# A change to a kernel

A Trainium2 kernel in Tile for eight cores. Each change is traced through the code before it is run; then its result is given, and at the end why.

## The inputs

From the reference program:

~~~python
D_MODEL = 1024
BATCH = 1
SEQ = 1024
DEPTH = 2
N_META = 16
ATT_HEAD_DIM = 64
ATT_HEADS = D_MODEL // ATT_HEAD_DIM
ATT_KV_HEADS = ATT_HEADS // 8
ATT_WIDTH = ATT_HEADS * ATT_HEAD_DIM
ATT_KV_WIDTH = ATT_KV_HEADS * ATT_HEAD_DIM
WINDOW = 128
ATT_BLOCK = 128
ROT_DIM = ATT_HEAD_DIM // 4
ROPE_THETA = 500000.0
M_HEADS = 4
M_V_DIM = D_MODEL // M_HEADS
M_QK_DIM = M_V_DIM // 2
M_WIDTH = M_HEADS * M_V_DIM
M_QK_WIDTH = M_HEADS * M_QK_DIM
CHUNK = 64
CONV_K = 4
MIX_WIDTH = ATT_WIDTH + M_WIDTH
SPLIT_SIZES = (ATT_WIDTH, ATT_KV_WIDTH, ATT_KV_WIDTH, ATT_WIDTH,
               M_QK_WIDTH, M_QK_WIDTH, M_WIDTH, M_HEADS, M_HEADS, M_WIDTH, M_WIDTH)
IN_WIDTH = sum(SPLIT_SIZES)
EPS = 1e-6
NEG = -1e30
kernel_name = "hymba_swa_sink_mlstm_hybrid"
_drawn_inputs = setup_float32
def setup_float32(seed: int = 0) -> dict:
    key = jax.random.key(0)
    ks = jax.random.split(key, 13)
    f32 = jnp.float32
    n = lambda k, shape, s: jax.random.normal(k, shape, f32) * s
    return {
        "x": n(ks[0], (BATCH, SEQ, D_MODEL), 1.0),
        "meta": n(ks[1], (N_META, D_MODEL), 1.0),
        "norm_g": 1.0 + n(ks[2], (DEPTH, D_MODEL), 0.02),
        "w_in": n(ks[3], (DEPTH, D_MODEL, IN_WIDTH), D_MODEL ** -0.5),
        "attn_q_norm_g": 1.0 + n(ks[4], (DEPTH, ATT_HEAD_DIM), 0.02),
        "attn_k_norm_g": 1.0 + n(ks[5], (DEPTH, ATT_HEAD_DIM), 0.02),
        "attn_sink": n(ks[6], (DEPTH, ATT_HEADS), 0.5),
        "mlstm_conv_w": n(ks[7], (DEPTH, CONV_K, 2 * M_QK_WIDTH), CONV_K ** -0.5),
        "mlstm_conv_b": n(ks[8], (DEPTH, 2 * M_QK_WIDTH), 0.02),
        "mlstm_b_i": n(ks[9], (DEPTH, M_HEADS), 0.1),
        "mlstm_b_f": jnp.linspace(3.0, 6.0, M_HEADS, dtype=f32)[None, :] + n(ks[10], (DEPTH, M_HEADS), 0.1),
        "mlstm_out_norm_g": 1.0 + n(ks[11], (DEPTH, M_WIDTH), 0.02),
        "w_out": n(ks[12], (DEPTH, MIX_WIDTH, D_MODEL), 0.5 * MIX_WIDTH ** -0.5),
    }
def setup_float32(seed=0):
    import zlib
    import numpy as np
    out = dict(_drawn_inputs(seed))
    spreads = {}
    factors = {'norm_g': 8.0,
     'attn_q_norm_g': 8.0,
     'attn_k_norm_g': 8.0,
     'attn_sink': 8.0,
     'mlstm_conv_b': 48.505,
     'mlstm_b_i': 64.0,
     'mlstm_out_norm_g': 8.0}
    for name, (base, spread) in spreads.items():
        noise = np.random.default_rng([zlib.crc32(name.encode()), seed]).standard_normal(out[name].shape)
        drawn = base * np.exp(spread * noise) if base else spread * noise
        out[name] = __import__('jax').numpy.asarray(drawn.astype(out[name].dtype))
    for name, factor in factors.items():
        out[name] = (out[name] * factor).astype(out[name].dtype)
    return out
def setup_inputs():
    return {k: jnp.asarray(v).astype(jnp.bfloat16) for k, v in setup_float32(0).items()}
~~~

## The kernel

This version passes the check below. Parts that the changes do not touch are left out, as marked.

~~~python
import math
import numpy as np
from concourse import mybir
import concourse.bass as bass
F = mybir.dt.float32
H = mybir.dt.float16
B = mybir.dt.bfloat16
U = mybir.dt.uint16
A = mybir.ActivationFunctionType
O = mybir.AluOpType
X = mybir.AxisListType.X
ET = mybir.EngineType
# ... lines 13 to 16 left out
NT = 9
WD = 273
FA, FB = 292, 258
GA, GB = 580, 514
GROUPS = ((0, 1, 2, 3, 4), (5, 6, 7, 8))
def input_shard_spec():
    return {}
def _consts():
# ... lines 25 to 27 left out
    mk = np.zeros((128, 2, WD), np.float32)
    mk[:, 0, 0:128], mk[:, 0, 128:256] = prev, own
    mk[:, 1, 16:144], mk[:, 1, 144:272] = prev, own
    mk0 = np.full((128, 2, WD), -1e30, np.float32)
    mk0[:, 0, 257:273] = own[:, 0:16]
    mk0[:, 1, 0:16] = own[:, 0:16]
    maskT = np.where(t[:, None] <= t[None, :], 1e30, -1e30).astype(np.float32)
# ... lines 35 to 38 left out
    rope = np.concatenate([c, c, -s, s], 1).astype(np.float32)
    rt = np.zeros((128, NT, 32), np.float32)
    rt[:16, 0] = rope[:16]
    for j in range(8):
        rt[:, j + 1] = rope[16 + 128 * j:16 + 128 * (j + 1)]
    oneh = np.zeros((8, 8), np.float32)
# ... lines 45 to 47 left out
    return mk, mk0, maskT, rt, oneh
def kernel(tc, ins, outs):
# ... lines 50 to 52 left out
    V, S, G, PE = nc.vector, nc.scalar, nc.gpsimd, nc.tensor
    D = nc.sync
    pid = nc.sync.partition_id()
    hp = pid // 2
    hf = pid % 2
    kvh = pid // 4
    mk_np, mk0_np, maskT_np, rt_np, oneh_np = _consts()
    def const(a, name, dt=None):
        return nc.inline_tensor(a.astype(dt) if dt else a, name=name)
    bf = ml_dtypes.bfloat16
    with tc.sbuf_pool(name="cst", bufs=1) as cp, tc.sbuf_pool(name="wk", bufs=2) as wp, \
            tc.psum_pool(name="ps", bufs=1) as pp:
        def ct(shape, dt, name):
            return cp.tile(shape, dt, name=name)
        def pa(shape, dt, name):
# ... lines 68 to 85 stand in the diff
        rcv = [ct([128, 8, FA], U, "rcvA"), ct([128, 8, FB], U, "rcvB")]
        wqk = rcv[0][:].rearrange("p a b -> p (a b)")[:, 0:1536].bitcast(B).rearrange("p (k c) -> p k c", k=8)
# ... lines 88 to 102 stand in the diff
                D.dma_start(Wo[l][:, 4 * q:4 * q + 4, :], wv[:, 4 * q:4 * q + 4, bass.ds(hf * 512, 512)])
        cw = ins["mlstm_conv_w"][:, :, :].rearrange("l t (s c) -> (l t) s c", s=2)
        cb = ins["mlstm_conv_b"][:, :].rearrange("l (s c) -> l s c", s=2)
        for s in range(2):
            D.dma_start(rows[16 + 8 * s:24 + 8 * s, :], cw[:, s, bass.ds(hp * 128, 128)])
        D.dma_start(rows[32:36, :], cb[:, :, bass.ds(hp * 128, 128)].rearrange("l s c -> (l s) c"))
# ... lines 109 to 138 stand in the diff
        V.tensor_copy(I16[:], Ibf[:])
        V.tensor_copy(I32[:], Ibf[:])
        ones = ct([128, 272], H, "ones")
        V.memset(ones[:], 1.0)
        onef = ct([128, 128], F, "onef")
        V.memset(onef[:], 1.0)
        neg = ct([128, 128], B, "neg")
# ... lines 146 to 150 left out
        shI = ct([16, 128], H, "shI")
        shJ = ct([16, 128], H, "shJ")
# ... lines 153 to 156 left out
        xT = ct([128, 8, 8, 128], B, "xT")
        xmT = ct([128, 8, 16], B, "xmT")
        Wlo = ct([128, 8, 192], H, "Wlo")
        W0h = W[0][:].bitcast(H)
        nxA = xn[:, 0:8 * GA].rearrange("p (r f) -> p r f", r=8)
        nxB = xn[:, 8 * GA:8 * (GA + GB)].rearrange("p (r f) -> p r f", r=8)
        nxv = (nxA.bitcast(H), nxB.bitcast(H))
        nxf = (nxA.bitcast(F), nxB.bitcast(F))
        kT = ct([128, 2, 1152], H, "kT")
        va = ct([128, NT, 64], H, "va")
        vm = ct([128, 128], H, "vm")
        xc = ct([128, 2, 1043], H, "xc")
        qk = ct([128, 2, 1040], H, "qk")
        vaug = ct([128, NT, 130], H, "vaug")
        qnb = [[ct([128, 7, 64], H, f"qn{l}{i}") for i in range(2)] for l in range(2)]
        C32 = ct([128, 129], F, "C32")
        C16 = ct([128, 129], H, "C16")
# ... lines 174 to 181 stand in the diff
        for i in range(2):
            G.memset(qnb[1][i][:], 0.0)
        def tn(j):
            return 16 if j == 0 else 128
# ... lines 186 to 249 stand in the diff
                for g in range(2):
                    for k in range(4):
                        PE.transpose(t[:, 4 * g + k, :], xo[:, g, 128 * k:128 * k + 128], Ibf[:])
                for k in range(4):
                    PE.transpose(m[:, k, :], xmo[:, 128 * k:128 * k + 128], Ibf[0:16, 0:16])
                S.copy(hT[:, :, 16:144], t[:, 0:4, :])
                S.copy(hT[:, :, 144:272], t[:, 4:8, :])
                S.copy(hT[:, :, 0:16], m[:])
            class Layer:
                pass
            def make(l):
                L = Layer()
                last = l == 1
                cc = 16.0 if last else 1.0
                Wx = W[1][:] if last else W0h
                gtk = wp.tile([128, 4, NT], F, name="gtk")
                rsT = wp.tile([128, 5, NT], F, name="rsT")
                rows_ = [None, None]
                carry = [None]
                st = {}
                def nl(j, k):
                    if not last:
                        return xmT[:, k, :] if j == 0 else xT[:, j - 1, k, :]
# ... lines 273 to 287 left out
                def scale(g):
                    js = GROUPS[g]
                    a, n = js[0], len(js)
                    if last:
                        v = nxf[g]
                        xi = 289 if g == 0 else 256
                        V.tensor_tensor(ssx[:, max(a, 1):a + n], v[:, 0::2, xi], v[:, 1::2, xi], O.add)
                        if g == 0:
                            V.tensor_tensor(ssx[:, 0:1], v[:, 0, 288:289], v[:, 1, 288:289], O.add)
                    ms = wp.tile([128, 8], F, name="ms")
                    r0 = wp.tile([128, 8], F, name="r0")
                    V.tensor_scalar(ms[:, 0:n], ssx[:, a:a + n], 1.0 / 1024, 1e-6, O.mult, O.add)
                    G.tensor_tensor(r0[:, 0:n], ms[:, 0:n], nhalf[:, 0:n], O.pow)
                    r16 = wp.tile([128, 8], H, name="r16")
                    V.tensor_scalar(r16[:, 0:n], r0[:, 0:n], cc, None, O.mult)
                    V.tensor_scalar(rsT[:, 0, a:a + n], r0[:, 0:n], cc, None, O.mult)
                    V.tensor_scalar(rsT[:, 1, a:a + n], r0[:, 0:n], cc / 2, None, O.mult)
                    V.tensor_scalar(rsT[:, 2, a:a + n], ms[:, 0:n], 1e-6 / cc ** 2, None, O.mult)
                    V.scalar_tensor_tensor(rsT[:, 3, a:a + n], ms[:, 0:n], 128.0 / cc, r0[:, 0:n], O.mult, O.mult)
                    V.tensor_scalar(rsT[:, 4, a:a + n], r0[:, 0:n], cc / 256, None, O.mult)
                    for js2 in ((0, 1, 2), (3, 4)) if g == 0 else (js,):
                        w = sum(tn(j) for j in js2)
                        b0 = c0(js2[0])
                        t = pb([128, 512], F, "rsb")
                        for j in js2:
                            o = c0(j) - b0
                            PE.matmul(t[:, o:o + tn(j)], r16[:, j - a:j - a + 1].to_broadcast([128, 128]), I16[:, 0:tn(j)], start=True, stop=True)
                        V.tensor_copy(rsB[:, b0:b0 + w], t[:, 0:w])
                def gates(g):
                    js = GROUPS[g]
                    a, n = js[0], len(js)
                    gp = pb([128, 5, 2], F, "gp")
                    for j in js:
                        for k in range(8):
                            PE.matmul(gp[0:tn(j), j - a, :], nl(j, k), Wif[l][:, k, :], start=k == 0, stop=k == 7)
                    if g == 0:
                        V.memset(gsb[:, 0, 0:1], -1e30)
                        V.memset(gsb[:, 1, 0:1], 60.0)
                        V.tensor_scalar(gsb[0:16, :, 0], gp[0:16, 0, :], rsT[0:16, 0, 0:1], None, O.mult)
                        V.tensor_tensor(gsb[:, :, 1:5], gp[:, 1:5, :].rearrange("p j s -> p s j"),
                                        rsT[:, 0, 1:5].unsqueeze(1).to_broadcast([128, 2, 4]), O.mult)
                    else:
# ... lines 330 to 335 stand in the diff
                        return wp.tile([128, n], dt, name=name, tag={"Mr": "nax", "aw": "xf"}.get(name, name), bufs=bufs)
                    xf = gt("xf")
                    V.tensor_scalar(xf[:], gr[:, 1, :], biff[:, l, 1:2], None, O.add)
                    nax = gt("nax")
                    V.scalar_tensor_tensor(nax[:], xf[:], -1.0, xf[:], O.mult, O.min)
                    S.activation(nax[:], nax[:], A.Exp)
                    S.activation(nax[:], nax[:], A.Ln, bias=1.0)
                    V.scalar_tensor_tensor(xf[:], xf[:], 0.0, nax[:], O.min, O.subtract)
                    Fc = gt("Fc")
                    V.tensor_tensor_scan(Fc[:], xf[:], zf[:], 0.0, O.add, O.add)
                    Gs = gt("Gs")
# ... lines 347 to 352 stand in the diff
                    gxs = wp.tile([1, 32], F, name="gxs", bufs=1)
                    V.tensor_copy(gxs[:], gx[0:1, 0:32])
                    rr = wp.tile([1, 128], F, name="rr")
                    V.memset(rr[:], 0.0)
                    init = 0.0
                    if g == 1:
                        V.tensor_copy(rr[0:1, 0:1], carry[0][0:1, 5:6])
# ... lines 360 to 365 stand in the diff
                    Mr = gt("Mr")
                    V.tensor_tensor_scan(Mr[:], Gs[:], Gs[:], rc[:, 0:1], O.max, O.max)
                    nM = gt("nM", bufs=2)
                    V.tensor_scalar(nM[:], Mr[:], -1.0, None, O.mult)
                    tk = wp.tile([128, 3, 128], F, name="tk", bufs=1)
                    G.tensor_scalar(tk[:, 0, :], Gs[:], LNLAM, None, O.add)
                    bw = gt("bw", 1)
                    V.tensor_scalar(bw[:], Mr[:, 127:128], -1.0, LNLAM, O.mult, O.add)
                    S.activation(tk[:, 1, :], Gs[:], A.Exp, bias=bw[:, 0:1])
                    V.tensor_tensor(Fc[:], nM[:], Fc[:], O.subtract)
                    V.tensor_scalar(Fc[:], Fc[:], THR, 80.0, O.add, O.min)
                    S.activation(tk[:, 2, :], Fc[:], A.Exp)
                    aw = gt("aw")
                    S.activation(aw[:], Mr[:], A.Exp, bias=rc[:, 0:1], scale=-1.0)
                    a16 = gt("a16", 128, H, 2)
# ... lines 381 to 386 stand in the diff
                    PE.matmul(gk[:, 3, :], onef[:], dd[:], start=True, stop=True)
                    V.tensor_copy(gtk[:, :, a:a + n], gk[:, :, 0:n])
                    rows_[g] = (nM, a16)
                def conv_in(p, s):
                    w = 272 if p == 0 else 256
                    b0 = c0(0 if p == 0 else 2 * p + 1)
                    z = pa([128, 272], F, "zcv")
# ... lines 394 to 401 left out
                def conv_out(p, s):
                    w = 272 if p == 0 else 256
                    b0 = c0(0 if p == 0 else 2 * p + 1)
                    z = pa([128, 272], F, "zcv2")
# ... lines 406 to 409 left out
                    S.activation(th[:, 0:w], z[:, 0:w], A.Tanh, scale=0.5)
                    V.scalar_tensor_tensor(qk[:, s, b0:b0 + w], th[:, 0:w], 1.0, z[:, 0:w], O.add, O.mult)
                def zq(j):
                    T = tn(j)
                    z = pa([128, 256], F, "zq")
                    for k in range(8):
                        PE.matmul(z[0:T, :], nl(j, k), Wx[:, k, 0:256], start=k == 0, stop=k == 7 and last, skip_group_check=True)
                        if not last:
                            PE.matmul(z[0:T, 0:192], nl(j, k), Wlo[:, k, :], start=False, stop=k == 7, skip_group_check=True)
                    z3 = z[0:T, 0:192].rearrange("p (h d) -> p h d", d=64)
                    sq = wp.tile([128, 3, 64], F, name="sqq", bufs=1)
                    S.activation(sq[0:T], z3, A.Square)
                    qg = wp.tile([128, 3, 64], F, name="qg")
                    V.tensor_tensor(qg[0:T], z3, gq2[0:T, l], O.mult)
                    S.activation(va[0:T, j, :], z[0:T, 192:256], A.Copy, scale=rsT[0:T, 0, j:j + 1])
# ... lines 425 to 427 left out
                    G.tensor_scalar(rs[0:T, 0:3], ss[0:T, 0:3], 1.0 / 64, rsT[0:T, 2, j:j + 1], O.mult, O.add)
                    rs2 = wp.tile([128, 4], F, name="rsq2")
                    G.tensor_tensor(rs2[0:T, 0:3], rs[0:T, 0:3], nhalf[0:T, 0:3], O.pow)
                    cosb = rope[0:T, j, 0:16].unsqueeze(1).to_broadcast([T, 3, 16])
                    ra = wp.tile([128, 3, 16], F, name="ra")
                    rb = wp.tile([128, 3, 16], F, name="rb2")
                    G.tensor_tensor(ra[0:T], qg[0:T, :, 0:16], cosb, O.mult)
# ... lines 435 to 440 stand in the diff
                        V.tensor_tensor(qn[0:T, 0:5:2, :], qg[0:T], rsb, O.mult)
                    else:
                        n32 = wp.tile([128, 3, 64], F, name="n32")
                        V.tensor_tensor(n32[0:T], qg[0:T], rsb, O.mult)
# ... lines 445 to 451 stand in the diff
                    for k in range(8):
                        PE.matmul(z[0:T, :], nl(j, k), Wx[:, k, 256:768], start=k == 0, stop=k == 7)
                    skip = last and j == 0
                    if not skip:
                        th = wp.tile([128, 384], F, name="thg")
                        S.activation(th[0:T], z[0:T, 0:384], A.Tanh, scale=rsT[0:T, 1, j:j + 1])
                    S.activation(vaug[0:T, j, 0:128], z[0:T, 384:512], A.Copy, scale=rsT[0:T, 0, j:j + 1])
                    if skip:
                        return
                    ga = wp.tile([128, 256], H, name="ga", bufs=3)
                    gmm = wp.tile([128, 128], H, name="gmm", bufs=4)
                    V.scalar_tensor_tensor(ga[0:T], th[0:T, 0:256], 1.0, z[0:T, 0:256], O.add, O.mult)
                    V.scalar_tensor_tensor(gmm[0:T], th[0:T, 256:384], 1.0, ga[0:T, 128:256], O.add, O.mult)
                    st[j].update(ga=ga, gm=gmm)
                def qkT(j):
                    T = tn(j)
                    qn = qnb[l][j % 2]
                    nt = 3 if last else 4
                    t = pb([128, 4, 128], H, "qkt")
                    for i in range(nt):
                        o = 2 * i if i < 3 else 5
                        PE.transpose(t[:, i, 0:T], qn[0:T, o:o + 2, :].rearrange("p h d -> p (h d)"), I16[0:T, 0:T])
                    qT = wp.tile([128, 2, 128], H, name="qT")
                    S.copy(qT[:, :, 0:T], t[:, 0:2, 0:T])
                    V.tensor_copy(kT[:, 0:nt - 2, 128 * j:128 * j + T], t[:, 2:nt, 0:T])
# ... lines 477 to 482 left out
                def scores(j):
# ... lines 484 to 490 left out
                        s = pp.tile([128, WD], F, name="S", tag="S", bufs=2)
# ... lines 492 to 509 left out
                def PT(j):
                    T = tn(j)
                    c = slice(c0(j), c0(j) + T)
                    t = pb([128, 6, 128], H, "pt")
                    if j < 8:
                        PE.transpose(t[0:T, 5, :], qk[:, 1, c], I16[:])
                        kw = wp.tile([128, 128], H, name="kw", bufs=3)
                        S.activation(kw[0:T], t[0:T, 5, :], A.Copy, scale=gtk[0:T, 1, j:j + 1])
                        st[j]["kw"] = kw
                    if last and j == 0:
                        return
                    P = st[j]["P"]
                    PE.transpose(t[:, 4, 0:T], P[0:T, 161:289], I16[0:T, 0:T])
                    pt = wp.tile([128, 5, 128], H, name="ptS")
                    if j > 0:
                        for i, o in enumerate((0, 128, 289, 417)):
                            PE.transpose(t[:, i, :], P[:, o:o + 128], I16[:])
                        V.tensor_copy(pt[:], t[:, 0:5, :])
                    else:
                        V.tensor_copy(pt[:, 4, 0:T], t[:, 4, 0:T])
                    st[j]["pt"] = pt
                def pv(j):
# ... lines 532 to 545 left out
                def ml1(j):
                    if last and j == 0:
                        return
                    T = tn(j)
                    c = slice(c0(j), c0(j) + T)
                    g = 0 if j < 5 else 1
                    nM, a16 = rows_[g]
                    i = j - 5 * g
                    m = pb([128, 3, 128], F, "m")
                    PE.matmul(m[0:T, 1, 0:T], I32[:, i:i + 1].to_broadcast([128, T]), nM[:, 0:T], start=True, stop=True)
                    PE.matmul(m[0:T, 0, 0:T], qk[:, 1, c], qk[:, 0, c], start=True, stop=True)
                    if j > 0:
                        PE.matmul(m[:, 2, 0:T], I16[:, i:i + 1].to_broadcast([128, 128]), a16[:, 0:T], start=True, stop=True)
                    ar = wp.tile([128, 128], F, name="ar")
                    V.scalar_tensor_tensor(ar[0:T, 0:T], m[0:T, 1, 0:T], gtk[0:T, 0, j:j + 1], maskT[0:T, 0:T], O.add, O.min)
                    S.activation(ar[0:T, 0:T], ar[0:T, 0:T], A.Exp)
                    es = wp.tile([128, 128], H, name="es")
                    V.tensor_tensor(es[0:T, 0:T], ar[0:T, 0:T], m[0:T, 0, 0:T], O.mult)
                    st[j]["es"] = es
                    if j > 0:
                        qa = wp.tile([128, 128], H, name="qa")
                        V.tensor_tensor(qa[:], qk[:, 0, c], m[:, 2, :], O.mult)
                        st[j]["qa"] = qa
                def ml2(j):
                    T = tn(j)
                    if not (last and j == 0):
# ... lines 572 to 580 left out
                        jk = wp.tile([128, 128], F, name="jk", bufs=1)
# ... lines 582 to 589 left out
                    if j < 8:
# ... lines 591 to 596 left out
                        G.tensor_copy(C16[:], C32[:])
                def yT(j):
                    if last and j == 0:
                        return
                    T = tn(j)
                    y = st[j]["y"]
                    t = pb([128, 2, 128], H, "yt")
                    for i in range(2):
                        PE.transpose(t[:, i, 0:T], y[0:T, i, :], I16[0:T, 0:T])
                    if j < 5:
                        v = snd[0][:].bitcast(H)[:, :, 0:288].rearrange("p s (c t) -> p s c t", c=2)
                    else:
                        v = snd[1][:].bitcast(H)[:, :, 0:256].rearrange("p s (c t) -> p s c t", c=2)
                    if j == 0:
                        for i in range(2):
                            V.tensor_copy(v[:, :, i, 0:16], t[:, i, 0:16].unsqueeze(1).to_broadcast([128, 8, 16]))
                    else:
                        a, o = (j - 1, 16) if j < 5 else (j - 5, 0)
                        for i in range(2):
                            V.tensor_copy(v[:, 2 * a + i, :, o:o + 128], t[:])
                def a2a(g):
                    tile_mesh_alltoall_device(tc, rcv[g][:], snd[g][:], replica_groups=RG, stream=f"a2a{l}{g}")
# ... lines 619 to 625 stand in the diff
                    V.tensor_tensor(ssum[:, :, 0:nt], rf[:, 0::2, q0:q0 + nt], rf[:, 1::2, q0:q0 + nt], O.add)
                    V.tensor_scalar(ssum[:, :, 0:nt], ssum[:, :, 0:nt], 1.0 / 256, 1e-6, O.mult, O.add)
# ... lines 628 to 633 stand in the diff
                    lo = xo_ if last else 0
                    for b in range(2):
                        rb = pa([128, 2, 144], F, "rbm")
                        for i in range(2):
                            hd = 2 * b + i
                            if lo < xo_:
                                PE.matmul(rb[:, i, 0:16], rsm[:, hd, 0:1].to_broadcast([128, 128]), I32[:, 0:16], start=True, stop=True)
                            PE.matmul(rb[:, i, xo_:wid], rsm[:, hd, nt - 1:nt].to_broadcast([128, 128]), I32[:], start=True, stop=True)
                        for i in range(2):
                            for q in range(2):
                                k = 4 * b + 2 * i + q
                                V.scalar_tensor_tensor(mix[:, k, lo:wid], rh[:, k, wid + lo:2 * wid], cols[:, 36 + 8 * l + k:37 + 8 * l + k],
# ... lines 646 to 654 stand in the diff
                        pay = wp.tile([128, GA if g == 0 else GB], U, name="pay", tag="pay", bufs=1)
                        sq = wp.tile([128, 4, 144], F, name="sqh", bufs=1)
                        ph = pay[:, 0:4 * nw].bitcast(H).rearrange("p (k t) -> p k t", k=4)
                        for b in range(2):
                            y = pa([128, 2, 144], F, "yo")
# ... lines 660 to 663 left out
                            hv = hT[:, 2 * b:2 * b + 2, hs]
                            V.scalar_tensor_tensor(hv, y[:, :, 0:nw], 64.0, hv, O.mult, O.add)
                            S.activation(sq[:, 2 * b:2 * b + 2, 0:nw], hv, A.Square)
                            V.tensor_tensor(ph[:, 2 * b:2 * b + 2, :], hv, gh[:, 2 * b:2 * b + 2].unsqueeze(2).to_broadcast([128, 2, nw]), O.mult)
                        ex[g] = (pay, sq)
# ... lines 669 to 674 stand in the diff
                        eo = xT[:].rearrange("p a k t -> p (a k t)")[:, 4096 * g:4096 * g + 4096].rearrange("p (r d) -> p r d", r=8)
                        tile_mesh_allgather_device(tc, eo, po[:], "R P F -> S P R F", replica_groups=RG, stream=f"ago{g}")
                        ov = outs[0][0, 512 * g:512 * g + 512, :].rearrange("(a p) (h d) -> p a h d", p=128, h=2)
                        ev = eo.rearrange("p (a h) d -> p a h d", h=2)
                        for h in range(2):
                            D.dma_start(ov[:, :, h, :], ev[:, :, h, :])
                def op_c(g):
                    pay, sq = ex[g]
                    n = 2 if g == 0 else 1
                    t = pb([128, 2], F, "ssh")
                    for i in range(n):
                        o = 16 * i if g == 0 else 0
                        for k in range(4):
                            PE.matmul(t[:, i:i + 1], sq[:, k, o:o + 128], onef[:, 0:1], start=k == 0, stop=k == 3)
                    q0 = 288 if g == 0 else 256
                    V.tensor_copy(pay[:].bitcast(F)[:, q0:q0 + n], t[:, 0:n])
                    dst = nxA if g == 0 else nxB
                    tile_mesh_allgather_device(tc, dst, pay[:], "R P F -> S P R F", replica_groups=RG, stream=f"agh{g}")
                def h_tok(g):
                    o = 16 if g == 0 else 144
                    t = pa([128, 4, 128], F, "ht")
# ... lines 696 to 721 stand in the diff
                    if i < NT:
# ... lines 723 to 768 stand in the diff
            L1.op_a(1)
            L1.op_b(1)
~~~

## The check

Each version is built for the chip and then run in the instruction-level simulator with its race detector on. The run must end, and the outputs must be finite and agree with the reference within bounds. A version can fail by a data race, a semaphore race, a deadlock, NaN or inf, wrong values, a read of memory that it has not written, or a refusal by the build. The simulator fills memory that was never written with NaN and refuses most reads of bytes that still belong to an earlier tile. Tile gives a tile its slot at its first write; tiles of one tag take their slots in the order in which the code first writes them, while other ready work may be reordered; a deadlock over slots is found when the kernel is built. The race detector takes semaphore waits and drains, with what follows from them, as order. Queue order serves between TensorE's matmuls and transposes, except in the row-tile case below; on another engine it does not order a compute instruction's write after an earlier compute instruction's read, whatever the distance. It also counts as data races, when nothing orders them, two engines on one PSUM bank and 32-partition quadrant, reads included; two matmuls from different row tiles of one tiling mode into one bank and quadrant; and two Pool instructions in which different Q7 cores both read or both write the same 16 partitions, the cores being counted from each operand's start partition. A wait on an engine's compute instruction covers its earlier compute instructions. Most reads of SBUF or PSUM bytes last written under another tensor's name are refused, padding included.

## Change 1, to the kernel above

~~~diff
--- before.py
+++ after.py
@@ -68,18 +68,20 @@
             return pp.tile(shape, dt, name=name, tag="A", bufs=3)
         def pb(shape, dt, name):
             return pp.tile(shape, dt, name=name, tag="B", bufs=3)
+        NR = 56
+        rows = ct([NR, 128], B, "rows")
         Ibf = ct([128, 128], B, "Ibf")
-        S.dma_start(Ibf[:], const(np.eye(128), "c_ibf", bf)[:, :])
         xm = ct([16, 1024], B, "xm")
-        S.dma_start(xm[:], ins["meta"][:, :])
         xn = ct([128, 8 * (GA + GB)], U, "xn")
         xtok = xn[:, 0:8192].bitcast(B).rearrange("p (j d) -> p j d", j=8)
-        NR = 56
-        rows = ct([NR, 128], B, "rows")
+        xd = ins["x"][0].rearrange("(j p) d -> p j d", p=128)
+        S.dma_start(Ibf[:], const(np.eye(128), "c_ibf", bf)[:, :])
+        S.dma_start(xtok[:, 0, :], xd[:, 0, :])
         S.dma_start(rows[0:16, :], ins["norm_g"][:, :].rearrange("l (k p) -> (l k) p", p=128))
-        for j in range(8):
-            S.dma_start(xtok[:, j, :], ins["x"][0, 128 * j:128 * j + 128, :])
         S.dma_start(rows[36:52, :], ins["mlstm_out_norm_g"][:, :].rearrange("l (k p) -> (l k) p", p=128))
+        S.dma_start(xm[:], ins["meta"][:, :])
+        for j, n in ((1, 1), (2, 2), (4, 2), (6, 2)):
+            S.dma_start(xtok[:, j:j + n, :], xd[:, j:j + n, :])
         W = [ct([128, 8, 1024], B, f"W{l}") for l in range(2)]
         Wif8 = [ct([128, 8, 8], B, f"Wif8{l}") for l in range(2)]
         snd = [ct([128, 8, FA], U, "sndA"), ct([128, 8, FB], U, "sndB")]
@@ -88,15 +90,16 @@
         sB = snd[1][:].rearrange("p a b -> p (a b)").bitcast(B)
         xo, xmo = sB[:, 0:1024].rearrange("p (g d) -> p g d", g=2), sB[0:16, 1024:1536]
         Wo = [ct([128, 16, 512], B, f"Wo{l}") for l in range(2)]
-        def load_w(l):
+        def load_w(l, part):
             wv = ins["w_in"][l].rearrange("(k p) c -> p k c", p=128)
-            D.dma_start(Wif8[l][:], wv[:, :, 4352:4360])
             for (o, n, d) in ((pid * 128, 128, 0), (1024 + kvh * 64, 64, 128), (1152 + kvh * 64, 64, 192),
                               (2304 + hp * 128, 128, 768), (2816 + hp * 128, 128, 896),
                               (1280 + pid * 128, 128, 256), (5384 + pid * 128, 128, 384),
-                              (4360 + pid * 128, 128, 512), (3328 + pid * 128, 128, 640)):
+                              (4360 + pid * 128, 128, 512), (3328 + pid * 128, 128, 640))[part]:
                 dst = wqk if l == 0 and d < 192 else W[l][:]
                 D.dma_start(dst[:, :, d:d + n], wv[:, :, bass.ds(o, n)])
+        def load_if(l):
+            D.dma_start(Wif8[l][:], ins["w_in"][l].rearrange("(k p) c -> p k c", p=128)[:, :, 4352:4360])
         def load_wo(l):
             wv = ins["w_out"][l].rearrange("(k p) c -> p k c", p=128)
             for q in range(4):
@@ -109,30 +112,31 @@
         D.dma_start(rows[52:56, :], ins["norm_g"][1, bass.ds(hf * 512, 512)].rearrange("(k p) -> k p", p=128))
         oneh = ct([128, 8], F, "oneh")
         D.dma_start(oneh[:], const(oneh_np, "c_oneh")[bass.ds(pid, 1), :].squeeze(0).partition_broadcast(128))
-        load_w(0)
-        gqk = ct([128, 2, 2, 64], B, "gqk")
-        S.dma_start(gqk[:, :, 0, :], ins["attn_q_norm_g"][:, :].partition_broadcast(128))
-        S.dma_start(gqk[:, :, 1, :], ins["attn_k_norm_g"][:, :].partition_broadcast(128))
-        rope = ct([128, NT, 32], F, "rope")
-        maskT = ct([128, 128], F, "maskT")
-        mk = ct([128, 2, 2, WD], B, "mk")
-        mk0 = ct([128, 2, WD], B, "mk0")
-        S.dma_start(rope[:], const(rt_np, "c_rope")[:, :, :])
-        S.dma_start(maskT[:], const(maskT_np, "c_maskT")[:, :])
-        mkd = const(mk_np, "c_mk", bf)
-        for l in range(2):
-            S.dma_start(mk[:, l], mkd[:, :, :])
-        S.dma_start(mk0[:], const(mk0_np, "c_mk0", bf)[:, :, :])
-        sinkb = ct([128, 2, 2], B, "sinkb")
-        D.dma_start(sinkb[:], ins["attn_sink"][:, bass.ds(pid * 2, 2)].partition_broadcast(128))
+        load_if(0)
+        load_w(0, slice(0, 4))
         bif = ct([128, 2, 2], B, "bif")
         D.dma_start(bif[:, :, 0:1], ins["mlstm_b_i"][:, bass.ds(hp, 1)].partition_broadcast(128))
         D.dma_start(bif[:, :, 1:2], ins["mlstm_b_f"][:, bass.ds(hp, 1)].partition_broadcast(128))
+        load_w(0, slice(4, 6))
+        gqk = ct([128, 2, 2, 64], B, "gqk")
+        D.dma_start(gqk[:, :, 0, :], ins["attn_q_norm_g"][:, :].partition_broadcast(128))
+        D.dma_start(gqk[:, :, 1, :], ins["attn_k_norm_g"][:, :].partition_broadcast(128))
+        rope = ct([128, NT, 32], F, "rope")
+        D.dma_start(rope[:], const(rt_np, "c_rope")[:, :, :])
+        load_w(0, slice(6, 9))
+        maskT = ct([128, 128], F, "maskT")
+        mks = ct([128, 3, 2, WD], B, "mks")
+        mk, mk0 = mks[:, 0:2], mks[:, 2]
+        D.dma_start(mks[:], const(np.stack([mk_np, mk_np, mk0_np], 1), "c_mk", bf)[:, :, :, :])
+        sinkb = ct([128, 2, 2], B, "sinkb")
+        D.dma_start(sinkb[:], ins["attn_sink"][:, bass.ds(pid * 2, 2)].partition_broadcast(128))
+        D.dma_start(maskT[:], const(maskT_np, "c_maskT")[:, :])
         for g in range(2):
             D.dma_start(xo[:, g, :], ins["x"][0, bass.ds(512 * g + hp * 128, 128), bass.ds(hf * 512, 512)])
         D.dma_start(xmo, ins["meta"][:, bass.ds(hf * 512, 512)])
         load_wo(0)
-        load_w(1)
+        load_if(1)
+        load_w(1, slice(0, 9))
         load_wo(1)
         I16 = ct([128, 128], H, "I16")
         I32 = ct([128, 128], F, "I32")
@@ -174,8 +178,9 @@
         gsb = ct([128, 2, 128], F, "gsb")
         ssx = ct([128, NT], F, "ssx")
         rsB = ct([128, 1040], H, "rsB")
-        for t_, v_ in ((kT, 0.0), (va, 0.0), (vm, 0.0), (gsb, 0.0), (ssx, 1.0)):
-            V.memset(t_[:], v_)
+        V.memset(ssx[:], 1.0)
+        for t_, v_ in ((va, 0.0), (vm, 0.0), (gsb, 0.0), (kT, 0.0)):
+            G.memset(t_[:], v_)
         G.memset(snd[0][:], 0)
         G.memset(xc[:, :, 0:3], 0.0)
         G.memset(vaug[:, :, 128:130], 1.0)
@@ -186,64 +191,79 @@
         def c0(j):
             return 0 if j == 0 else 16 + 128 * (j - 1)
         with tc.manual_schedule(engines={ET.PE}):
+            def sqx(j):
+                jk = wp.tile([128, 1152], B, name="jkx", tag="mixm", bufs=1)[:, 0:1024]
+                S.activation(jk, xtok[:, j, :], A.Square, accum_out=ssx[:, j + 1:j + 2])
+            def xpose(j):
+                xps = pa([128, 8, 128], B, "xps")
+                for k in range(8):
+                    PE.transpose(xps[:, k, :], xtok[:, j, k * 128:(k + 1) * 128], Ibf[:])
+                V.tensor_copy(xT[:, j], xps[:])
             V.tensor_copy(shI[:, 96:112], Ibf[0:16, 0:16])
             V.tensor_copy(shJ[:, 112:128], Ibf[0:16, 0:16])
+            xpose(0)
+            sqx(0)
             cps = pb([128, NR], B, "cps")
             PE.transpose(cps[:], rows[:], Ibf[0:NR, 0:NR])
             cols = ct([128, NR], F, "cols")
             V.tensor_copy(cols[:], cps[:])
             gb16 = ct([128, 8], B, "gb16")
             V.tensor_copy(gb16[:], cps[:, 0:8])
-            gh = ct([128, 4], F, "gh")
-            V.tensor_scalar(gh[:], cols[:, 52:56], 1.0 / 16, None, O.mult)
             xmp = pb([128, 8, 16], B, "xmp")
             for k in range(8):
                 PE.transpose(xmp[:, k, :], xm[:, k * 128:(k + 1) * 128], Ibf[0:16, 0:16])
             V.tensor_copy(xmT[:], xmp[:])
             jk = wp.tile([128, 1152], B, name="jkx", tag="mixm", bufs=1)[:, 0:1024]
             S.activation(jk[0:16], xm[:], A.Square, accum_out=ssx[0:16, 0:1])
-            for j in range(8):
-                xps = pa([128, 8, 128], B, "xps")
-                for k in range(8):
-                    PE.transpose(xps[:, k, :], xtok[:, j, k * 128:(k + 1) * 128], Ibf[:])
-                V.tensor_copy(xT[:, j], xps[:])
-                jk = wp.tile([128, 1152], B, name="jkx", tag="mixm", bufs=1)[:, 0:1024]
-                S.activation(jk, xtok[:, j, :], A.Square, accum_out=ssx[:, j + 1:j + 2])
-            Wif = []
-            for l in range(2):
+            Wif = [ct([128, 8, 2], H, f"wif{l}") for l in range(2)]
+            def make_if(l):
                 tmp = wp.tile([128, 16, 4], F, name="wiftmp", bufs=1)
                 V.tensor_tensor(tmp[:].rearrange("p (k s) h -> p k (s h)", s=2), Wif8[l][:],
                                 oneh[:].unsqueeze(1).to_broadcast([128, 8, 8]), O.mult)
                 wf = wp.tile([128, 8, 2], F, name="wff", bufs=1)
                 V.tensor_reduce(wf[:].rearrange("p k s -> p (k s)"), tmp[:], X, O.add)
-                wb = ct([128, 8, 2], H, f"wif{l}")
                 if l == 0:
-                    V.tensor_tensor(wb[:], wf[:], cols[:, 0:8].unsqueeze(2).to_broadcast([128, 8, 2]), O.mult)
+                    V.tensor_tensor(Wif[l][:], wf[:], cols[:, 0:8].unsqueeze(2).to_broadcast([128, 8, 2]), O.mult)
                 else:
-                    V.tensor_copy(wb[:], wf[:])
-                Wif.append(wb)
-            V.tensor_tensor(W0h[:, :, 0:192], wqk, gb16[:].unsqueeze(2).to_broadcast([128, 8, 192]), O.mult)
-            for k in range(8):
-                V.scalar_tensor_tensor(Wlo[:, k, :], wqk[:, k, :], cols[:, k:k + 1], W0h[:, k, 0:192], O.mult, O.subtract)
-            for i, (d, n) in enumerate(((192, 64), (768, 128), (896, 128), (256, 128), (384, 128), (512, 128), (640, 128))):
-                e = G if i in (2, 4, 6) else V
-                e.tensor_tensor(W0h[:, :, d:d + n], W[0][:, :, d:d + n], gb16[:].unsqueeze(2).to_broadcast([128, 8, n]), O.mult)
-            gq2 = ct([128, 2, 3, 64], F, "gq2")
-            V.tensor_scalar(gq2[:, :, 0, :], gqk[:, :, 0, :], 0.125, None, O.mult)
-            V.tensor_scalar(gq2[:, :, 1, :], gqk[:, :, 0, :], 0.125, None, O.mult)
-            V.tensor_copy(gq2[:, :, 2, :], gqk[:, :, 1, :])
-            biff = ct([128, 2, 2], F, "biff")
-            V.tensor_copy(biff[:], bif[:])
-            V.tensor_copy(mk[:, :, 0, 256:257], sinkb[:, :, 0:1])
-            V.tensor_copy(mk[:, :, 1, 272:273], sinkb[:, :, 1:2])
-            V.tensor_copy(mk0[:, 0, 256:257], sinkb[:, 0, 0:1])
-            V.tensor_copy(mk0[:, 1, 272:273], sinkb[:, 0, 1:2])
+                    V.tensor_copy(Wif[l][:], wf[:])
+            def scale_w(e, d, n):
+                e.tensor_tensor(W0h[:, :, d:d + n], (wqk if d == 0 else W[0][:])[:, :, d:d + n],
+                                gb16[:].unsqueeze(2).to_broadcast([128, 8, n]), O.mult)
+            make_if(0)
+            for j in range(1, 4):
+                xpose(j)
+                sqx(j)
+            scale_w(V, 0, 192)
             diag = ct([128, 2, 2, 5, 128], H, "diag")
-            for l in range(2):
+            def make_diag(l):
                 for s in range(2):
                     for t in range(5):
                         c = 16 + 8 * s + 4 * l + t if t < 4 else 32 + 2 * l + s
                         G.tensor_scalar(diag[:, l, s, t, :], I16[:], cols[:, c:c + 1], 1.0, O.mult, O.mult)
+            gq2 = ct([128, 2, 3, 64], F, "gq2")
+            biff = ct([128, 2, 2], F, "biff")
+            gh = ct([128, 4], F, "gh")
+            def prep_a():
+                for k in range(8):
+                    V.scalar_tensor_tensor(Wlo[:, k, :], wqk[:, k, :], cols[:, k:k + 1], W0h[:, k, 0:192], O.mult, O.subtract)
+                scale_w(V, 192, 64)
+                scale_w(V, 768, 128)
+                scale_w(G, 896, 128)
+                make_diag(0)
+                V.tensor_copy(biff[:], bif[:])
+                V.tensor_scalar(gq2[:, :, 0, :], gqk[:, :, 0, :], 0.125, None, O.mult)
+                V.tensor_scalar(gq2[:, :, 1, :], gqk[:, :, 0, :], 0.125, None, O.mult)
+                V.tensor_copy(gq2[:, :, 2, :], gqk[:, :, 1, :])
+            def prep_b():
+                scale_w(V, 256, 128)
+                scale_w(G, 384, 128)
+                scale_w(V, 512, 128)
+                scale_w(V, 640, 128)
+            def prep_c():
+                V.tensor_copy(mk[:, :, 0, 256:257], sinkb[:, :, 0:1])
+                V.tensor_copy(mk[:, :, 1, 272:273], sinkb[:, :, 1:2])
+                V.tensor_copy(mk0[:, 0, 256:257], sinkb[:, 0, 0:1])
+                V.tensor_copy(mk0[:, 1, 272:273], sinkb[:, 0, 1:2])
             def own_x():
                 t = pa([128, 8, 128], B, "xop")
                 m = pb([128, 4, 16], B, "xmop")
@@ -330,6 +350,8 @@
                         V.tensor_tensor(gsb[:, :, 0:4], gp[:, 0:4, :].rearrange("p j s -> p s j"),
                                         rsT[:, 0, 5:9].unsqueeze(1).to_broadcast([128, 2, 4]), O.mult)
                     gr = pb([128, 2, 128], F, "gr")
+                    gst = {}
+                    L.gst = gst
                     PE.transpose(gr[:, 0, :], gsb[:, 0, :], I32[:])
                     PE.transpose(gr[:, 1, :], gsb[:, 1, :], I32[:])
                     def gt(name, n=128, dt=F, bufs=1):
@@ -347,6 +369,11 @@
                     V.scalar_tensor_tensor(Gs[:], gr[:, 0, :], biff[:, l, 0:1], Fc[:], O.add, O.subtract)
                     gm = gt("gmx", 1)
                     V.tensor_reduce(gm[:], Gs[:], X, O.max)
+                    gst.update(Fc=Fc, Gs=Gs, gm=gm, gt=gt)
+                def gates2(g):
+                    a, n = GROUPS[g][0], len(GROUPS[g])
+                    gst = L.gst
+                    Fc, Gs, gm, gt = gst["Fc"], gst["Gs"], gst["gm"], gst["gt"]
                     gx = pb([128, 64], F, "gx")
                     PE.matmul(gx[0:1, 0:16], gm[:], I32[:, 0:16], start=True, stop=True)
                     PE.matmul(gx[0:1, 16:32], Fc[:, 127:128], I32[:, 0:16], start=True, stop=True)
@@ -360,6 +387,12 @@
                         init = rr[0:1, 0:1]
                     V.tensor_tensor_scan(rr[0:1, 1:n + 1], gxs[0:1, 0:n], gxs[0:1, 16:16 + n], init, O.max, O.add)
                     carry[0] = rr
+                    gst.update(rr=rr)
+                def gates3(g):
+                    a, n = GROUPS[g][0], len(GROUPS[g])
+                    gst = L.gst
+                    Fc, Gs, gt, rr = gst["Fc"], gst["Gs"], gst["gt"], gst["rr"]
+                    gx = pb([128, 64], F, "gx2")
                     PE.matmul(gx[:, 32:33], rr[:], I32[0:1, 0:1], start=True, stop=True)
                     rc = gt("rc", 1)
                     V.tensor_copy(rc[:], gx[:, 32:33])
@@ -381,6 +414,11 @@
                     V.tensor_copy(a16[:], aw[:])
                     dd = gt("dd", 16)
                     V.tensor_scalar(dd[:], I32[:, 0:16], aw[:, 127:128], None, O.mult)
+                    gst.update(tk=tk, dd=dd, nM=nM, a16=a16)
+                def gates4(g):
+                    a, n = GROUPS[g][0], len(GROUPS[g])
+                    gst = L.gst
+                    tk, dd, nM, a16 = gst["tk"], gst["dd"], gst["nM"], gst["a16"]
                     gk = pb([128, 4, 16], F, "gk")
                     for i in range(3):
                         PE.matmul(gk[:, i, :], tk[:, i, :], I32[:, 0:16], start=True, stop=True)
@@ -435,6 +473,10 @@
                     G.tensor_tensor(rb[0:T, :, 0:8], qg[0:T, :, 8:16], rope[0:T, j, 16:24].unsqueeze(1).to_broadcast([T, 3, 8]), O.mult)
                     G.tensor_tensor(rb[0:T, :, 8:16], qg[0:T, :, 0:8], rope[0:T, j, 24:32].unsqueeze(1).to_broadcast([T, 3, 8]), O.mult)
                     G.tensor_tensor(qg[0:T, :, 0:16], ra[0:T], rb[0:T], O.add)
+                    st[j] = dict(qg=qg, rs2=rs2)
+                def zq2(j):
+                    T = tn(j)
+                    qg, rs2 = st[j]["qg"], st[j]["rs2"]
                     qn = qnb[l][j % 2]
                     rsb = rs2[0:T, 0:3].unsqueeze(2).to_broadcast([T, 3, 64])
                     if last:
@@ -445,7 +487,6 @@
                         S.copy(qn[0:T, 0:5:2, :], n32[0:T])
                         G.tensor_tensor(qn[0:T, 1:6:2, :], n32[0:T], qn[0:T, 0:5:2, :], O.subtract)
                         G.tensor_copy(qn[0:T, 6, :], qn[0:T, 4, :])
-                    st[j] = {}
                 def zg(j):
                     T = tn(j)
                     z = pa([128, 512], F, "zg")
@@ -619,7 +660,6 @@
                 ex = {}
                 def op_a(g):
                     rf = rcv[g][:].bitcast(F)
-                    rh = rcv[g][:].bitcast(H)
                     nt = 2 if g == 0 else 1
                     q0 = 144 if g == 0 else 128
                     ssum = wp.tile([128, 4, 2], F, name="ssum")
@@ -628,6 +668,11 @@
                     rsm = wp.tile([128, 4, 2], F, name="rsm")
                     i0 = nt - 1 if last else 0
                     G.tensor_tensor(rsm[:, :, i0:nt], ssum[:, :, i0:nt], nhalf[:, 0:4 * (nt - i0)].rearrange("p (a b) -> p a b", a=4), O.pow)
+                    ex[g] = rsm
+                def op_m(g):
+                    rsm = ex[g]
+                    rh = rcv[g][:].bitcast(H)
+                    nt = 2 if g == 0 else 1
                     mix = wp.tile([128, 8, 144], H, name="mixm", tag="mixm", bufs=1)
                     xo_ = 16 if g == 0 else 0
                     wid = xo_ + 128
@@ -646,9 +691,12 @@
                                                        rb[:, i, lo:wid], O.mult, O.mult)
                     ex[g] = (rh, mix, lo, wid)
                 def op_b(g):
-                    rh, mix, lo, wid = ex[g]
+                    if not last:
+                        rh, mix, lo, wid = ex[g]
+                    else:
+                        rh, lo, wid = rcv[g][:].bitcast(H), 16 - 16 * g, 144 - 16 * g
                     def mkk(k):
-                        return rh[:, k, lo:wid] if k < 8 else mix[:, k - 8, lo:wid]
+                        return rh[:, k, lo:wid] if k < 8 else ex[g][1][:, k - 8, lo:wid]
                     if not last:
                         hs = slice(0, 144) if g == 0 else slice(144, 272)
                         nw = wid
@@ -669,6 +717,8 @@
                     else:
                         y = pa([128, 512], F, "yf")
                         for k in range(16):
+                            if k == 8:
+                                op_m(g)
                             PE.matmul(y[:], mkk(k), Wo[1][:, k, :], start=k == 0, stop=k == 15)
                         po = wp.tile([128, 512], B, name="po")
                         V.scalar_tensor_tensor(po[:], y[:], 64.0, htok[:, g, :], O.mult, O.add)
@@ -696,26 +746,35 @@
                     for k in range(4):
                         PE.transpose(t[:, k, :], hT[:, k, o:o + 128], I32[:])
                     S.copy(htok[:, g, :].rearrange("p (k t) -> p k t", k=4), t[:])
-                for f in (scale, gates, conv_in, conv_out, zq, zg, qkT, scores, PT, pv, ml1, ml2, yT, a2a, op_a, op_b, op_c, h_tok):
+                for f in (scale, gates, gates2, gates3, gates4, a2a, op_a, op_m, op_b, op_c, h_tok):
                     setattr(L, f.__name__, f)
-                def it(i, mid=None):
+                def it(i, *hooks):
+                    hooks = dict(hooks)
+                    def at(n):
+                        for f in hooks.get(n, ()):
+                            f()
                     pairs = {0: ((0, 0), (0, 1)), 2: ((1, 0),), 3: ((1, 1),), 5: ((2, 0), (2, 1)), 6: ((3, 0),), 7: ((3, 1),)}.get(i, ())
                     if i < NT:
                         zq(i)
                     if i >= 2:
                         ml2(i - 2)
+                    at(0)
                     if 1 <= i <= NT:
                         scores(i - 1)
-                    if mid:
-                        mid()
                     for q in pairs:
                         conv_in(*q)
+                    at(1)
                     if i < NT:
                         zg(i)
+                        zq2(i)
+                    at(2)
+                    if i == NT:
+                        ml1(i - 1)
+                    if 1 <= i <= NT:
+                        PT(i - 1)
                     for q in pairs:
                         conv_out(*q)
-                    if 1 <= i <= NT:
-                        PT(i - 1)
+                    if 1 <= i < NT:
                         ml1(i - 1)
                     if i >= 2:
                         yT(i - 2)
@@ -723,46 +782,51 @@
                         qkT(i)
                     if 1 <= i <= NT:
                         pv(i - 1)
+                    at(3)
                 L.it = it
                 return L
             L0, L1 = make(0), make(1)
+            def c(f, *a):
+                return lambda: f(*a)
+            xpose(4)
             L0.scale(0)
             L0.gates(0)
-            L0.scale(1)
-            L0.it(0)
-            L0.it(1)
-            own_x()
-            L0.it(2)
-            L0.gates(1)
-            for i in range(3, 7):
-                L0.it(i)
+            prep_a()
+            for j in range(5, 8):
+                xpose(j)
+            for j in range(4, 8):
+                sqx(j)
+            prep_b()
+            prep_c()
+            L0.it(0, (0, [c(L0.gates2, 0)]), (2, [c(L0.gates3, 0)]), (3, [c(L0.scale, 1)]))
+            L0.it(1, (1, [c(L0.gates4, 0)]), (3, [own_x]))
+            V.tensor_scalar(gh[:], cols[:, 52:56], 1.0 / 16, None, O.mult)
+            make_diag(1)
+            L0.it(2, (3, [c(make_if, 1)]))
+            L0.it(3, (1, [c(L0.gates, 1)]))
+            L0.it(4, (1, [c(L0.gates2, 1)]), (3, [c(L0.gates3, 1)]))
+            L0.it(5, (2, [c(L0.gates4, 1)]))
+            L0.it(6)
             L0.a2a(0)
-            L0.it(7)
-            L0.op_a(0)
-            L0.it(8, lambda: L0.op_b(0))
-            L0.op_c(0)
+            L0.it(7, (2, [c(L0.op_a, 0)]), (3, [c(L0.op_m, 0)]))
+            L0.it(8, (1, [c(L0.op_b, 0)]), (2, [c(L0.op_c, 0)]))
             L0.it(9)
             L0.it(10)
             L0.a2a(1)
             L1.scale(0)
             L1.gates(0)
-            L1.it(0)
-            L0.op_a(1)
-            L1.it(1, lambda: L0.op_b(1))
-            L0.op_c(1)
-            L1.it(2)
-            L1.h_tok(0)
-            L1.it(3)
-            L1.h_tok(1)
+            L1.it(0, (1, [c(L1.gates2, 0)]), (2, [c(L1.gates3, 0), c(L0.op_a, 1)]))
+            L1.it(1, (0, [c(L0.op_m, 1)]), (1, [c(L1.gates4, 0), c(L0.op_b, 1)]), (2, [c(L0.op_c, 1)]))
+            L1.it(2, (1, [c(L1.h_tok, 0)]))
+            L1.it(3, (1, [c(L1.h_tok, 1)]))
             L1.it(4)
             L1.scale(1)
             L1.gates(1)
-            L1.it(5)
-            L1.it(6)
+            L1.it(5, (1, [c(L1.gates2, 1)]), (3, [c(L1.gates3, 1)]))
+            L1.it(6, (2, [c(L1.gates4, 1)]))
             L1.a2a(0)
-            L1.it(7)
-            L1.op_a(0)
-            L1.it(8, lambda: L1.op_b(0))
+            L1.it(7, (2, [c(L1.op_a, 0)]))
+            L1.it(8, (1, [c(L1.op_b, 0)]))
             L1.it(9)
             L1.it(10)
             L1.a2a(1)
~~~

### Trace

**Step 1. Hunks in order.**
- Loads: `rows` moves up. x arrives through `xd` in five transfers, and `xm` loads later.
- `load_w(l, part)` takes slices, and `load_if` loads `Wif8`.
- `mk` and `mk0` become views of one tile, `mks` [128,3,2,273]. gqk, rope and the masks move to the sync queue.
- Memsets of `va`, `vm`, `gsb` and `kT` move to GpSimd.
- The prologue is split into `sqx`, `xpose`, `make_if`, `scale_w`, `make_diag`, `prep_a`, `prep_b` and `prep_c`. `gq2`, `biff` and `gh` are declared there, and their writes are moved.
- `gates` is cut into `gates`, `gates2`, `gates3` and `gates4`, with a new B-tag tile `gx2`.
- `zq2` is split from `zq`, and `op_m` from `op_a`. The last layer calls `op_m` inside the `y` chain at k == 8.
- `it` gets hooks. `PT` now precedes `conv_out`, and `ml1(8)` precedes `PT(8)`.
- The driver order is rewritten.

**Step 2. Loads.** Are all 56 partitions of `rows` filled before `PE.transpose(cps[:], rows[:], ...)`? The writes cover 0:16, 16:32 (s = 0 and 1), 32:36, 36:52 and 52:56, which is all of them. The x transfers (0), (1), (2,3), (4,5), (6,7) cover the eight blocks. The `load_w(0)` slices 0:4, 4:6 and 6:9 cover all nine pieces, and layer 1 uses 0:9. `mks` is filled by one transfer whose stacked shape is [128,3,2,273], so both views have data before `prep_c` changes the sink columns.

**Step 3. Prologue before `scale(0)`.** Group 0 reads `ssx[:, 0:5]`. Column 0 comes from the `xm` square, and columns 1 to 4 from `sqx(0)` and then `sqx(1)` to `sqx(3)`. `gates(0)` multiplies `nl(j, k)` for j = 0 to 4, meaning `xmT` and `xT` blocks 0 to 3, and these are transposed by `xpose(0)` and the loop `range(1, 4)`. `Wif[0]` is written by `make_if(0)`. All of these precede the call.

**Step 4. The remaining operands of `gates(0)`.** The driver reads:

`xpose(4)`, `L0.scale(0)`, `L0.gates(0)`, `prep_a()`.

After the split, `gates` still runs up to `gst.update(Fc=Fc, Gs=Gs, gm=gm, gt=gt)`. Its body therefore contains `V.tensor_scalar(xf[:], gr[:, 1, :], biff[:, l, 1:2], None, O.add)` and `V.scalar_tensor_tensor(Gs[:], gr[:, 0, :], biff[:, l, 0:1], ...)`.

Who writes `biff`, and when? It is declared by `biff = ct([128, 2, 2], F, "biff")`, which only names a tile. The only printed write is `V.tensor_copy(biff[:], bif[:])`, and that line now sits inside `prep_a`. The definition of `prep_a` emits nothing, and its call follows `L0.gates(0)`. In the old order, the copy stood in the prologue ahead of every layer call.

With l = 0, the first read takes `biff[:, 0, 1:2]`, four bytes on each of 128 partitions. No instruction has written them at that point of the trace.

**Step 5. Could the scheduler repair that order?** Dependencies are derived from the order in which accesses are traced. A read traced before a write becomes a write-after-read edge, so the copy in `prep_a` must come after the two reads. Reordering of ready work cannot lift the copy over that edge. `biff` is a fresh `cst` tile with one slot and its own name, so no earlier writer under that name exists. The DMA into `bif` fills a different tile and does not help. The omitted lines between 146 and 181 precede the declaration of `biff`, so they cannot write it. The read therefore meets bytes never written, on every schedule.

**Step 6. How it surfaces.** The bytes are unwritten and the simulator fills such memory with NaN. A NaN would go through `xf`, `Fc` and `Gs` into every gate, but the offending event is the read itself. A tile gets its slot at its first write, so the build may already stop at a read of a tile that has no slot. The printed code does not decide which of the two stops it.

**Step 7. Other names from the moved prologue.** `gq2` is read in `zq`, first called by `it(0)` after `prep_a`. `Wlo` and columns 0:256 and 768:1024 of `W0h` are ready from `scale_w(V, 0, 192)` and `prep_a`, and 256:768 from `prep_b`, ahead of `zg(0)`. `gh` is written after `it(1)`, and its reader `op_b(0)` is in `it(8)`. `diag[:, 1]` and `Wif[1]` are written in L0 trips 1 to 2, ahead of L1. Of the moved names, only `biff` is late.

**Step 8. Gate pieces against their readers.** In L0, `gates4(0)` runs at hook 1 of `it(1)`, before `PT(0)` reads `gtk` and `ml1(0)` reads `rows_[0]`. `gates4(1)` runs at hook 2 of `it(5)`, and j = 5 is first used in `it(6)`. In L1, `gates4(1)` runs at hook 2 of `it(6)`, and `at(2)` stands before `PT(i - 1)`, so it is just in time. The one-buffer tiles `Fc`, `Gs` and `tk` are finished before the next `gates` call in each case.

**Step 9. `PT` ahead of `conv_out`.** `PT(j)` reads `qk[:, 1, c]`. Tiles 3 and 4 are written at `it(3)` and `PT(3)` is in `it(4)`. Tiles 5 and 6 are written at `it(5)` and `PT(5)` is in `it(6)`. Tiles 7 and 8 are written at `it(7)` and `PT(7)` is in `it(8)`. No reader overtakes its writer.

**Step 10. `op_m` inside the `y` chain.** Tag A has three slots: `y` keeps one, and the two `rbm` tiles take the others. `mkk(k)` for k of 8 or more reads `ex[g][1]` after `op_m` has set the tuple. `lo, wid` are 16, 144 for g = 0 and 0, 128 for g = 1, the same as in `op_m`. The TensorE order is k = 0 to 7, the `rbm` matmuls, then 8 to 15. The `rbm` tiles lie in other banks, and the Trainium skill's PSUM page limits a `first_mm` clear to the output's own bank, so the partial sum of `y` survives.

**Step 11. Weighing.** One fault is certain on every schedule: `gates(0)` of layer 0 reads `biff` before `prep_a` writes it. Nothing else examined fails, and the fault falls near the start of the program. The forecast is a stop at a read of memory never written, with a build refusal or NaN as the less likely face of the same fault.

Verdict before the run: it reads memory that it has not written, or goes out of bounds (chance of passing: 3 in 100).

### Result

The version read memory that it had not written, or went out of bounds.

~~~text
concourse.bass_interp.WorkerFailure: Worker process crashed during simulation: 1 (exit code 1), 2 (exit code 1), 3 (exit code 1), 4 (exit code 1), 5 (exit code 1), 6 (exit code 1), 7 (exit code 1), 8 (exit code 1)
Worker 1 raised RuntimeError: Attempt to read data for sbuf tensor biff_307 (id: 69) accessed memory that's uninitialized
(The other workers' errors are in this exception's `raised`, and on stderr.)
~~~

## Trying a fix

Steps 4 and 5 already found this: the refused tensor, biff_307, is the `biff` whose only write sits in `prep_a`, called after `L0.gates(0)`. The copy must be issued before that call; directly after the declaration, ahead of every reader, suffices.

~~~diff
--- before.py
+++ after.py
@@ -243,4 +243,5 @@
             gq2 = ct([128, 2, 3, 64], F, "gq2")
             biff = ct([128, 2, 2], F, "biff")
+            V.tensor_copy(biff[:], bif[:])
             gh = ct([128, 4], F, "gh")
             def prep_a():
@@ -251,5 +252,4 @@
                 scale_w(G, 896, 128)
                 make_diag(0)
-                V.tensor_copy(biff[:], bif[:])
                 V.tensor_scalar(gq2[:, :, 0, :], gqk[:, :, 0, :], 0.125, None, O.mult)
                 V.tensor_scalar(gq2[:, :, 1, :], gqk[:, :, 0, :], 0.125, None, O.mult)
~~~

The copy reads `bif`, whose two transfers are issued earlier, and both gate reads now follow a write covering all of `biff`. No tile, slot or byte is added, and no PSUM access moves. The remaining risk is a second fault behind this early stop, in the split gates, the hooks or the reordered collectives; the printed orders of writers and readers there appear sound. Chance of passing: 83 in 100.

The patched version passed the check.

The pass confirms that the early copy supplies the written bytes and that the check finds no second fault behind the stop; no chip ran the patched version. The patch cures the fault. All else of the change stays; only this copy leaves `prep_a`. Just before `L0.gates(0)` would serve too. The try called the collectives reordered, but they keep their order among themselves; only the `op_c` and `op_b` calls that issue some of them moved against the surrounding compute. The hooks and these moves passed only together, so none is proven alone.

## Why change 1 failed

The rule is the check's, confirmed by the message: for most reads, this one included, bytes must be written before they are read, and Tile takes that order from the traced code. Before the change the copy stood in the prologue, ahead of every layer call.

A chip would be harmed (not run): by the code's order, layer 0's first gate group would add whatever bytes SBUF held in place of the biases.

The trace in hindsight. Step 4 decided it, by asking who writes `biff` and following the driver's call order; step 5 closed the escape through reordering. Both hold. Recounts agree: `rows` covers 56 partitions, x has five transfers, `scale_w` covers columns 0:1024, and `lo, wid` are 16, 144 and 0, 128.

Step 5 ruled out left-out lines only up to 181; the later left-out lines in `make` were not addressed, and the message settles that nothing there had written `biff` in time. Step 6 left open where the run stops: the build went through and the simulator refused the read. The patched version, in which only the `biff` copy moved, passed, which supports step 7's claim that no other moved name is late.

To carry over. When a prologue is cut into helper functions and a consumer is cut into stages, list for each moved write its first reader in the driver's call order, and check which reads remain in the first stage. A `def` emits nothing until it is called.
